# A change to a kernel

A Trainium2 kernel in raw Bass. Each change is traced through the code before it is run; then its result is given, and at the end why.

## The inputs

From the reference program:

~~~python
D_MODEL = 1024
BATCH = 1
SEQ = 1024
DEPTH = 1
CHUNK = 64
Q_BLOCK = 128
HEAD_DIM = D_MODEL // 16
NEG_INF = -1e30
H_A = 4
H_IDX = 4
D_IDX = HEAD_DIM // 2
TOPK_MAX = 256
H_B = 4
CONV_K = 4
H_C = 4
N_PREV_CHUNKS = 8
MAX_REL_PAST = 128
N_REL = CHUNK + MAX_REL_PAST
H_D = 4
DQ_D = HEAD_DIM // 2
W_A = H_A * HEAD_DIM
W_B = H_B * HEAD_DIM
W_C = H_C * HEAD_DIM
W_D = H_D * 2 * DQ_D
W_BRANCH = W_A
N_BRANCH = 4
COL_SIZES = (W_A, W_A, W_A, H_IDX * D_IDX, D_IDX, H_IDX,
             W_B, W_B, W_B, H_B, H_B, W_B,
             W_C, W_C, W_C,
             W_D, W_D, W_D)
C_IN = sum(COL_SIZES)
N_GROUPS = 4
EXPERTS_PER_GROUP = 8
N_EXPERTS = N_GROUPS * EXPERTS_PER_GROUP
TOP_K_INNER = 2
F_EXPERT = D_MODEL // 2
MOE_BLOCK = 128
kernel_name = 'hybrid_gated_dsa_mlstm_band_diffattn_hmoe'
_drawn_inputs = setup_inputs
def setup_inputs(seed: int = 0) -> dict:
    key = jax.random.key(seed)
    ks = jax.random.split(key, 24)
    f32 = jnp.float32
    nl = DEPTH
    def nrm(k, shape, scale):
        return jax.random.normal(k, shape, f32) * scale
    return {
        'x': nrm(ks[0], (BATCH, SEQ, D_MODEL), 1.0),
        'norm_mix_g': 1.0 + nrm(ks[1], (nl, D_MODEL), 0.01),
        'w_in': nrm(ks[2], (nl, D_MODEL, C_IN), D_MODEL ** -0.5),
        'conv_w': nrm(ks[3], (nl, CONV_K, 2 * W_B), CONV_K ** -0.5),
        'conv_b': nrm(ks[4], (nl, 2 * W_B), 0.01),
        'mlstm_i_bias': nrm(ks[5], (nl, H_B), 0.1),
        'mlstm_f_bias': jnp.linspace(3.0, 6.0, H_B, dtype=f32)[None, :] + nrm(ks[6], (nl, H_B), 0.1),
        'mlstm_norm_g': 1.0 + nrm(ks[7], (nl, W_B), 0.01),
        'relpos_bias': nrm(ks[8], (nl, H_C, N_REL), 0.1),
        'diff_lambda': nrm(ks[9], (nl, 4, DQ_D), 0.1),
        'diff_norm_g': 1.0 + nrm(ks[10], (nl, W_D), 0.01),
        'w_branch': nrm(ks[11], (nl, N_BRANCH, W_BRANCH, D_MODEL), W_BRANCH ** -0.5),
        'w_gate': nrm(ks[12], (nl, D_MODEL, N_BRANCH * D_MODEL), D_MODEL ** -0.5),
        'w_out': nrm(ks[13], (nl, D_MODEL, D_MODEL), (N_BRANCH * D_MODEL) ** -0.5),
        'norm_ffn_g': 1.0 + nrm(ks[14], (nl, D_MODEL), 0.01),
        'router_group_w': nrm(ks[15], (nl, D_MODEL, N_GROUPS), D_MODEL ** -0.5),
        'router_group_b': nrm(ks[16], (nl, N_GROUPS), 0.01),
        'router_expert_w': nrm(ks[17], (nl, D_MODEL, N_EXPERTS), D_MODEL ** -0.5),
        'router_expert_b': nrm(ks[18], (nl, N_EXPERTS), 0.01),
        'expert_w1': nrm(ks[19], (nl, N_EXPERTS, D_MODEL, F_EXPERT), D_MODEL ** -0.5),
        'expert_w3': nrm(ks[20], (nl, N_EXPERTS, D_MODEL, F_EXPERT), D_MODEL ** -0.5),
        'expert_w2': nrm(ks[21], (nl, N_EXPERTS, F_EXPERT, D_MODEL), F_EXPERT ** -0.5),
        'final_norm_g': 1.0 + nrm(ks[22], (D_MODEL,), 0.01),
    }
def setup_inputs(seed=0):
    import zlib
    import numpy as np
    out = dict(_drawn_inputs(seed))
    spreads = {}
    factors = {'norm_mix_g': 2.824,
     'conv_b': 27.349,
     'mlstm_i_bias': 64.0,
     'mlstm_norm_g': 45.869,
     'relpos_bias': 8.0,
     'diff_lambda': 4.0,
     'diff_norm_g': 27.688,
     'router_group_b': 31.801,
     'router_expert_b': 11.526,
     'final_norm_g': 31.862,
     'norm_ffn_g': 5.579}
    for name, (base, spread) in spreads.items():
        noise = np.random.default_rng([zlib.crc32(name.encode()), seed]).standard_normal(out[name].shape)
        drawn = base * np.exp(spread * noise) if base else spread * noise
        out[name] = jnp.asarray(drawn.astype(out[name].dtype))
    for name, factor in factors.items():
        out[name] = (out[name] * factor).astype(out[name].dtype)
    return out
~~~

## The kernel

This version passes the check below. Parts that the changes do not touch are left out, as marked.

~~~python
from contextlib import ExitStack
import concourse.bass as bass
from concourse import mybir
F32 = mybir.dt.float32
F32R = mybir.dt.float32r
I32 = mybir.dt.int32
U32 = mybir.dt.uint32
ALU = mybir.AluOpType
ACT = mybir.ActivationFunctionType
AX = mybir.AxisListType
P = 128
SEQ = 1024
DM = 1024
NT = SEQ // P
KC = DM // P
CH = 64
HD = 64
NH = 4
W = NH * HD
# ... lines 20 to 26 left out
GW = W + 3 * NH
# ... lines 28 to 31 left out
N_OV = (2 * SEQ - NE) // CAP
# ... lines 33 to 51 left out
    sem, count = chain
    def link(ins):
        count[0] += 1
        ins.then_inc(sem, 1)
        eng.wait_ge(sem, count[0])
    return link
def build(nc, a):
    ctx = ExitStack()
    with ctx:
# ... lines 61 to 65 left out
        def sem(name):
            return nc.alloc_semaphore(name=name)
# ... lines 68 to 73 left out
        s.sb, s.sem, s.dram = sb, sem, dram
        s.dve_chain, s.act_chain, s.pool_chain = ((sem(n), [0]) for n in ("dve_chain", "act_chain", "pool_chain"))
        s.psum = ctx.enter_context(nc.psum_tensor("psum", [P, 8, 512], F32))
        s.ident = sb("ident", [P, P], 204)
        s.h_hi, s.h_lo = sb("h_hi", [P, KC, SEQ], 0, F32R), sb("h_lo", [P, KC, SEQ], 32, F32R)
        s.q1, s.k1, s.v1 = sb("q1", [P, 2, SEQ], 64), sb("k1", [P, 2, SEQ], 72), sb("v1", [P, NT, W], 80)
# ... lines 80 to 137 left out
        s.sem = early_sem
        project(nc, a, s)
        attend(nc, a, s)
        s.sem = late_sem = sem
# ... lines 142 to 155 left out
        s.late = {n: sb("late_" + n, shape, at) for n, shape, at in (
# ... lines 157 to 177 left out
        s.sem = fresh_sem
        mix(nc, a, s)
        routing = route(nc, a, s)
        s.sem = late_sem
# ... lines 182 to 209 left out
def project(nc, a, s):
    sb, sem, psum = s.sb, s.sem, s.psum
    xs = sb("xs", [P, NT, DM], 64)
    w12, w12_lo = sb("w12", [P, KC, GW], 139.25), sb("w12_lo", [P, KC, GW], 139.25, F32R)
# ... lines 214 to 223 left out
    rstd = sb("rstd", [P, NT], 205.125)
    ssq = sb("ssq", [P, NT], 205.25)
    ifb = sb("ifb", [NH, 2], 205.375)
    conv = sb("conv", [P, 4, 5], 205.5)
    eps = sb("eps", [P, 1], 205.875)
    one = sb("one", [NH, 1], 205.9375)
    far = sb("far", [P, NH, 768], 122.75)
    rel = sb("rel", [P, NH, N_REL], 134.75)
    kt = sb("kt", [P, NT, W], 147.25)
    wts = [sb(f"wts{i}", [P, NH, P], 147.25 + 2 * i) for i in range(2)]
    o_sum = sb("o_sum", [P, NH, HD + 1], 151.25)
    vw = sb("vw", [P, NT - 1, NH, HD + 1], 155.25)
    state = sb("state", [P, NT - 1, NH, HD + 1], 163.25)
    ex = [sb(f"ex{i}", [P, NH, P], 187.25 + 2 * i) for i in range(2)]
    ends = sb("ends", [P, 2, NT, NH], 201.25)
    decay = sb("decay", [P, 3, NT, NH], 201.5)
    inv = sb("inv_b", [P, NH], 205)
    sq = sb("sq_b", [P, NT * NH, HD], 155.25)
    ms = sb("ms_b", [P, NT * NH], 205.5)
    squares_summed, roots = sem("squares_summed_b"), sem("roots_b")
    s.y_ready = sem("y_ready")
    negb = sb("negb", [P, NT, NH, P], 88.25)
    neg_out, neg_in = sem("neg_out"), sem("neg_in")
    s.gainB, s.gainD = sb("gainB", [P, W], 197.25), sb("gainD", [P, W], 198.25)
# ... lines 248 to 254 stand in the diff
    eps_ready, gain_in = sem("eps_ready"), sem("gain_in1")
    root_ready, normed = sem("root_ready"), sem("normed")
    xT_ready, h_high, h_low = sem("xT_ready"), sem("h_high"), sem("h_low")
    tok_ready, tok_taken = sem("tok_ready"), sem("tok_taken")
    gate_rows = sem("gate_rows")
    soft_ready, rows_done = sem("soft_ready"), sem("rows_done")
    idx_proj_taken = sem("idx_proj_taken")
    idx_ready, idx_taken, relu_used = sem("idx_ready"), sem("idx_taken"), sem("relu_used")
    gate_cols, gate_cols_taken = sem("gate_cols"), sem("gate_cols_taken")
    proj_taken = sem("proj_taken")
    conv_ready, sig_ready, conv_done = sem("conv_ready"), sem("sig_ready"), sem("conv_done")
    v_stored = [sem(f"v_stored{i}") for i in range(2)]
    tile_stored = [sem(f"tile_stored{i}") for i in range(2)]
    loads_in, o_ready, lam_ready = sem("loads_in"), sem("o_ready"), sem("lam_ready")
    s.gain_ready = gain_ready = sem("gain_ready")
    prep_ready, prep_taken = sem("prep_ready"), sem("prep_taken")
    step_ready, state_ready, b_arg = sem("step_ready"), sem("state_ready"), sem("b_arg")
    b_scores, b_exp, b_masked = sem("b_scores"), sem("b_exp"), sem("b_masked")
    b_weights, b_pv, b_normed = sem("b_weights"), sem("b_pv"), sem("b_normed")
    idx_blocks = list(range(2, NT))
    SPILLED = range(T_QC, T_QD)
    kept = {T_QB: s.q1, T_KB: s.k1, T_QD: s.q2, T_KD: s.k2}
    B_AT = T_QC + 2
    def heads_of(x):
        return x.rearrange("p (h d) -> p h d", d=HD + 1)
    def tile_home(i):
        first = i - i % 2
        return kept[first][:, i % 2, :]
    def spill_place(i):
        kind, slot = (0, i - T_QC) if i < T_QA else (1, i - T_QA)
        return s.spill[kind, :, slot * SEQ:(slot + 1) * SEQ]
    with nc.Block() as block:
        @block.sync
        def _(sp):
            for t in range(NT):
                sp.dma_start(xs[:, t, :], a["x"][t * P:(t + 1) * P, :]).then_inc(x_in[t], 16)
# ... lines 291 to 297 stand in the diff
            for i in range(2):
                s.load_w(sp, i)
            sp.dma_start(s.gainB[:, :], a["g_mlstm"].partition_broadcast(P)).then_inc(loads_in, 16)
            sp.dma_start(s.gainD[:, :], a["g_diff"].partition_broadcast(P)).then_inc(loads_in, 16)
            sp.dma_start(s.lam_in[:, :, :], a["lam"].partition_broadcast(P)).then_inc(loads_in, 16)
            sp.wait_ge(far_ready, 1)
            sp.dma_start(s.shifted, far[:, :, :]).then_inc(far_out, 16)
            sp.wait_ge(tok_ready, NT)
            sp.dma_start(wv[:, :, :], a["w_V"][0]).then_inc(wv_in, 16)
            for i in range(2):
                s.after_tile(sp, i)
                s.load_w(sp, i + 2)
            sp.wait_ge(tok_ready, 2 * NT)
            sp.dma_start(wv[:, :, :], a["w_V"][1]).then_inc(wv_in, 16)
            sp.wait_ge(rows_done, 1)
            sp.dma_start(s.negm_rows.rearrange("t h n -> h t n"), s.negm[:, :].rearrange("h (t n) -> h t n", n=P)
                         ).then_inc(neg_out, 16)
            for i in range(2, T_QC):
                s.after_tile(sp, i)
                s.load_w(sp, i + 2)
            for t in range(NT):
                sp.wait_ge(tok_taken, 2 * NT + t + 1)
                for kind in range(2):
                    at = 4 * SEQ + t * W
                    sp.dma_start(s.spill[1 - kind, :, at:at + W], v_buf[t % 2][:, kind * W:(kind + 1) * W]
# ... lines 323 to 337 left out
        def _(pool):
            pool.memset(eps[:, :], EPS).then_inc(eps_ready, 1)
# ... lines 340 to 349 left out
            pool.tensor_copy(far[:, :, 0:511], rel[:, :, 0:1].to_broadcast([P, NH, 511]))
            pool.tensor_copy(far[:, :, 511:511 + N_REL], rel[:, :, :])
            pool.tensor_copy(far[:, :, 511 + N_REL:768],
                             rel[:, :, N_REL - 1:N_REL].to_broadcast([P, NH, 768 - 511 - N_REL])).then_inc(far_ready, 1)
            pool.wait_ge(xT_ready, 2 * KC)
            pool.memset(s.vB[:, :, :, HD:HD + 1], 1.0).then_inc(const_ready, 1)
            pool.wait_ge(loads_in, 48)
            pool.wait_ge(o_ready, 1)
            for t in range(NT):
                ins = pool.tensor_tensor(s.oB[:, t, :], s.oB[:, t, :], s.gainB[:, :], ALU.mult)
            ins.then_inc(gain_ready, 1)
            pool.tensor_scalar(s.gainD[:, :], s.gainD[:, :], 0.8, 0.0, ALU.mult, ALU.add)
            for b in range(NT):
                pool.wait_ge(b_exp, b + 1)
                e = ex[b % 2][:, :, :]
                pool.affine_select(out=e, in_=e, compare_op=ALU.is_ge, fill=0.0, base=0,
                                   pattern=[[0, NH], [1, P]], channel_multiplier=-1).then_inc(b_masked, 1)
        @block.scalar
        def _(act):
            link = chained(act, s.act_chain)
            def h_out(t):
                for q in range(2):
                    act.wait_ge(xT_ready, 2 * t + q + 1)
                    nc.scalar.activation(s.h_hi[:, 4 * q:4 * q + 4, t * P:(t + 1) * P],
                                         psum[:, (2 * t + q) % 4, :].rearrange("p (c n) -> p c n", n=P),
                                         ACT.Copy).then_inc(h_high, 1)
            def tok_out(t):
                act.wait_ge(tok_ready, t + 1)
# ... lines 378 to 383 stand in the diff
                    nc.scalar.activation(relu[t % 2][:, :], xs[:, t, :], ACT.Square,
                                         accum_out=ssq[:, t:t + 1]).then_inc(squared, 1)
# ... lines 386 to 398 stand in the diff
                    s.split_high(act, 1)
                if t >= 4:
                    tok_out(t - 4)
            act.wait_ge(const_ready, 3)
            act.wait_ge(small_in, 32)
            act.wait_ge(tok_taken, NT)
            nc.scalar.activation(s.oB[:, :, :], s.oB[:, :, :], ACT.Sigmoid).then_inc(o_ready, 1)
            act.wait_ge(gate_rows, 2)
            link(nc.scalar.activation(rows[0][:, :], psum[0:NH, 4:6, :].rearrange("p a b -> p (a b)"),
                                      ACT.Identity, bias=ifb[:, 0:1]))
            link(nc.scalar.activation(rows[1][:, :], psum[0:NH, 6:8, :].rearrange("p a b -> p (a b)"),
                                      ACT.Identity, bias=ifb[:, 1:2]))
            link(nc.scalar.activation(rows[2][:, :], rows[1][:, :], ACT.Abs))
            link(nc.scalar.activation(rows[2][:, :], rows[2][:, :], ACT.Exp, scale=-1.0))
            nc.scalar.activation(rows[2][:, :], rows[2][:, :], ACT.Ln, bias=one[:, 0:1]).then_inc(soft_ready, 1)
            def v_high(c):
                act.wait_ge(wv_in, 16 * (c + 1))
                for q in range(4):
                    nc.scalar.activation(wv_hi[:, 2 * q:2 * q + 2, :], wv[:, 2 * q:2 * q + 2, :],
                                         ACT.Copy).then_inc(wv_high, 1)
            v_high(0)
            for n in range(4):
                s.after_tile(act, n // 2)
# ... lines 422 to 487 left out
            nc.scalar.activation(decay[:, :, :, :], decay[:, :, :, :], ACT.Exp).then_inc(prep_taken, 1)
            for i in range(T_QC, NTT):
                b = i - B_AT
                if 0 <= b < NT:
                    act.wait_ge(b_arg, b + 2)
                    nc.scalar.activation(ex[b % 2][:, :, :], ex[b % 2][:, :, :], ACT.Exp).then_inc(b_exp, 1)
                if b == NT:
                    act.wait_ge(squares_summed, 1)
                    nc.scalar.activation(ms[:, :], ms[:, :], ACT.Sqrt, bias=eps[:, 0:1],
# ... lines 497 to 501 left out
        def _(dve):
            link = chained(dve, s.dve_chain)
            def convolve(n):
                dve.wait_ge(proj_taken, n + 1)
                src, y = tile_home(T_QB + n), conv_y[n % 2][:, :]
                link(nc.vector.tensor_scalar(y, src, conv[:, n, 3:4], conv[:, n, 4:5], ALU.mult, ALU.add))
                for k in range(3):
                    d = 3 - k
                    ins = nc.vector.scalar_tensor_tensor(out=y[:, d:], in0=src[:, 0:SEQ - d],
                                                         scalar=conv[:, n, k:k + 1], in1=y[:, d:],
                                                         op0=ALU.mult, op1=ALU.add)
                    if k < 2:
                        link(ins)
                ins.then_inc(conv_ready, 1)
            def silu(n):
                dve.wait_ge(sig_ready, n + 1)
                nc.vector.tensor_tensor(tile_home(T_QB + n), conv_y[n % 2][:, :], relu[n % 2][:, :],
                                        ALU.mult).then_inc(conv_done, 1)
                dve.wait_ge(conv_done, n + 1)
            def h_rest(t):
                for q in range(2):
                    dve.wait_ge(h_high, 2 * t + q + 1)
                    toks = slice(t * P, (t + 1) * P)
                    nc.vector.tensor_tensor(s.h_lo[:, 4 * q:4 * q + 4, toks],
                                            psum[:, (2 * t + q) % 4, :].rearrange("p (c n) -> p c n", n=P),
# ... lines 527 to 546 stand in the diff
            def v_low(c):
                for q in range(4):
                    dve.wait_ge(wv_high, 4 * c + q + 1)
                    nc.vector.tensor_tensor(wv_lo[:, 2 * q:2 * q + 2, :], wv[:, 2 * q:2 * q + 2, :],
                                            wv_hi[:, 2 * q:2 * q + 2, :].bitcast(F32), ALU.subtract).then_inc(wv_low, 1)
            v_low(0)
            dve.wait_ge(soft_ready, 1)
            link(nc.vector.tensor_scalar(rows[1][:, :], rows[1][:, :], 0.0, None, ALU.min))
            link(nc.vector.tensor_tensor(rows[1][:, :], rows[1][:, :], rows[2][:, :], ALU.subtract))
            link(nc.vector.memset(rows[3][:, :], 1.0))
            link(nc.vector.tensor_tensor_scan(rows[2][:, :], rows[3][:, :], rows[1][:, :], 0.0,
                                              ALU.mult, ALU.add))
            link(nc.vector.tensor_tensor(rows[0][:, :], rows[0][:, :], rows[2][:, :], ALU.subtract))
            link(nc.vector.tensor_tensor_scan(rows[3][:, :], rows[0][:, :], rows[0][:, :], 0.0,
                                              ALU.max, ALU.max))
            link(nc.vector.tensor_scalar(s.negm[:, :], rows[3][:, :], -1.0, None, ALU.mult))
            nc.vector.tensor_tensor(rows[1][:, :], s.negm[:, :], rows[2][:, :],
                                    ALU.subtract).then_inc(rows_done, 1)
            s.split_low(dve, 2)
            dve.wait_ge(far_out, 16)
            n = 0
            for b in idx_blocks:
                wd = width(b)
                sc = s.sel[:, SEL_AT[b]:SEL_AT[b] + wd]
# ... lines 571 to 599 left out
                                                     op0=ALU.mult, op1=ALU.add, accum_out=s.lam[:, k:k + 1])
            ins.then_inc(lam_ready, 1)
            s.select(link, 34)
            dve.wait_ge(prep_ready, 1)
            link(nc.vector.tensor_copy(ends[:, :, :, :].rearrange("p k t h -> p (k t h)"),
                                       psum[:, 3, 0:2 * NT * NH]))
            link(nc.vector.memset(decay[:, 1:3, 0, :], 0.0))
            nc.vector.tensor_tensor(decay[:, 0, :, :], s.a_tok[:, :, :], ends[:, 0, :, :], ALU.add)
            nc.vector.tensor_tensor(decay[:, 1, 1:NT, :], ends[:, 1, 1:NT, :], ends[:, 0, 0:NT - 1, :],
                                    ALU.subtract)
            nc.vector.tensor_tensor(decay[:, 2, 1:NT, :], ends[:, 0, 1:NT, :], ends[:, 0, 0:NT - 1, :],
                                    ALU.subtract).then_inc(b_arg, 1)
            s.select(link, 8)
            def b_exponent(b):
                if b == 0:
                    dve.wait_ge(neg_in, 16)
                if b >= 2:
                    dve.wait_ge(b_weights, b - 1)
                link(nc.vector.tensor_tensor(ex[b % 2][:, :, :], negb[:, b, :, :],
                                             s.a_tok[:, b, :].unsqueeze(2).to_broadcast([P, NH, P]), ALU.add))
                nc.vector.tensor_scalar(ex[b % 2][:, :, :], ex[b % 2][:, :, :], 0.0, None,
                                        ALU.min).then_inc(b_arg, 1)
            def b_norm(b):
                dve.wait_ge(b_pv, b + 1)
# ... lines 624 to 633 stand in the diff
                link(nc.vector.tensor_tensor(inv[:, :], o[:, :, HD], s.enm[:, b, :], ALU.max))
                link(nc.vector.scalar_tensor_tensor(out=inv[:, :], in0=o[:, :, HD], scalar=-1.0,
                                                    in1=inv[:, :], op0=ALU.mult, op1=ALU.max))
                link(nc.vector.reciprocal(inv[:, :], inv[:, :]))
                nc.vector.tensor_tensor(
                    s.q1[:, :, b * P:(b + 1) * P].rearrange("p c (h d) -> p c h d", d=HD),
                    o[:, :, 0:HD].rearrange("p (c h) d -> p c h d", c=2),
                    inv[:, :].rearrange("p (c h) -> p c h", c=2).unsqueeze(3).to_broadcast([P, 2, 2, HD]),
                    ALU.mult).then_inc(b_normed, 1)
                dve.wait_ge(b_normed, b + 1)
            dve.wait_ge(prep_taken, NT // 2 + 1)
            nc.vector.tensor_tensor(vw[:, :, :, :], s.vB[:, 0:NT - 1, :, :],
                                    decay[:, 0, 0:NT - 1, :].unsqueeze(3).to_broadcast([P, NT - 1, NH, HD + 1]),
                                    ALU.mult).then_inc(state_ready, 1)
            s.split_low(dve, T_QC + 2)
            for b in range(NT - 1):
                dve.wait_ge(step_ready, b + 1)
                step = heads_of(psum[:, b % 4, 0:NH * (HD + 1)])
                if b:
                    link(nc.vector.tensor_tensor(state[:, b, :, :], state[:, b - 1, :, :],
                                                 decay[:, 2, b, :].unsqueeze(2).to_broadcast([P, NH, HD + 1]),
                                                 ALU.mult))
                    ins = nc.vector.tensor_tensor(state[:, b, :, :], state[:, b, :, :], step, ALU.add)
                else:
                    ins = nc.vector.tensor_copy(state[:, b, :, :], step)
# ... lines 659 to 662 left out
            for i in range(B_AT, NTT):
# ... lines 664 to 668 left out
                heads = s.q1[:, :, :].rearrange("p c (n d) -> p (c n) d", d=HD)
                if b == NT:
                    link(nc.vector.tensor_tensor(sq[:, :, :], heads, heads, ALU.mult))
                    nc.vector.tensor_reduce(out=ms[:, :], in_=sq[:, :, :], axis=AX.X, op=ALU.add
                                            ).then_inc(squares_summed, 1)
                s.split_low(dve, i + 1)
                if b < NT:
                    s.select(link, 5)
                elif b == NT:
                    dve.wait_ge(roots, 1)
                    link(nc.vector.reciprocal(ms[:, :], ms[:, :]))
                    link(nc.vector.tensor_tensor(heads, heads, ms[:, :].unsqueeze(2).to_broadcast([P, NT * NH, HD]),
                                                 ALU.mult))
                else:
                    dve.wait_ge(gain_ready, 1)
                    yy = s.q1[:, :, :].rearrange("p c (t n) -> p c t n", n=P)
                    nc.vector.tensor_tensor(yy, yy, s.oB[:, :, :].rearrange("p t (c n) -> p c t n", c=2),
                                            ALU.mult).then_inc(s.y_ready, 1)
                    dve.wait_ge(lam_ready, 2)
                    link(nc.vector.tensor_tensor(s.lam[:, 4:5], s.lam[:, 3:4], s.lam[:, 2:3], ALU.subtract))
                    link(nc.vector.tensor_scalar(s.lam[:, 4:5], s.lam[:, 4:5], -0.2, None, ALU.add))
                if b < NT:
                    dve.wait_ge(b_scores, 2 * b + 2)
# ... lines 692 to 701 stand in the diff
            pe.wait_ge(ident_ready, 2)
            def tok_part(n, bank, cols, w_hi, w_lo, first, count):
# ... lines 704 to 709 stand in the diff
                if first + count == 3 * KC:
                    ins.then_inc(tok_ready, 1)
            def turn(t):
                pe.wait_ge(normed, t + 1)
                for q in range(2):
                    n = 2 * t + q
                    if n >= 4:
                        pe.wait_ge(h_low, n - 3)
                    for c in range(4):
                        ins = nc.tensor.transpose(psum[:, n % 4, c * P:(c + 1) * P],
                                                  xs[:, t, (4 * q + c) * P:(4 * q + c + 1) * P], s.ident[:, :])
                    ins.then_inc(xT_ready, 1)
            turn(0)
            for t in range(NT):
# ... lines 724 to 730 stand in the diff
                tok_part(t, 4 + t % 4, GW, w12_hi, w12_lo, 0, 3 * KC)
            pe.wait_ge(tok_taken, NT)
            for g in range(2):
                for t in range(NT):
                    ins = nc.tensor.transpose(psum[0:NH, 4 + 2 * g + t // 4, (t % 4) * P:(t % 4 + 1) * P],
                                              s.g12[:, t, NH * (g + 1):NH * (g + 2)], s.ident[:, :])
                ins.then_inc(gate_rows, 1)
            def head(x, h, b):
                r = HD * (h % 2)
                return x[r:r + HD, h // 2, b * P:(b + 1) * P]
            def b_ends():
                pe.wait_ge(tok_taken, 3 * NT)
                for g in range(NH):
                    nc.tensor.matmul(psum[:, 3, g:NT * NH:NH], s.sel4[:, g, :], s.negm[:, P - 1:SEQ:P],
                                     start=True, stop=True)
                for t in range(NT):
                    ins = nc.tensor.transpose(psum[:, 3, (NT + t) * NH:(NT + t + 1) * NH],
                                              s.negm[:, t * P:(t + 1) * P], s.ident[0:NH, 0:NH])
                ins.then_inc(prep_ready, 1)
            def b_keys(n):
                if n == 0:
                    pe.wait_ge(conv_done, 4)
                if n >= 2:
                    pe.wait_ge(prep_taken, n - 1)
                for q in range(4):
                    b, c = 2 * n + q // 2, q % 2
                    ins = nc.tensor.transpose(psum[:, n % 2, q * P:(q + 1) * P],
                                              s.k1[:, c, b * P:(b + 1) * P], s.ident[:, :])
                ins.then_inc(prep_ready, 1)
            def b_step(b):
                pe.wait_ge(state_ready, max(1, b - 2))
                for c in range(2):
                    ins = nc.tensor.matmul(psum[:, b % 4, 2 * c * (HD + 1):2 * (c + 1) * (HD + 1)],
                                           kt[:, b, c * P:(c + 1) * P],
# ... lines 765 to 791 stand in the diff
                    pe.wait_ge(b_normed, b)
                for h in range(NH):
                    ins = nc.tensor.matmul(psum[:, 3, h * (HD + 1):(h + 1) * (HD + 1)],
                                           wts[b % 2][:, h, :], s.vB[:, b, h, :], start=True, stop=True)
                ins.then_inc(b_pv, 1)
            def b_part(i, p):
                b = i - B_AT
                if i == T_QC:
                    if p == 0:
                        b_ends()
                    elif p <= NT // 2:
                        b_keys(p - 1)
                elif i == T_QC + 1:
                    if 2 <= p < 5:
                        b_step(2 * p - 4)
                        b_step(2 * p - 3)
# ... lines 808 to 819 stand in the diff
                pe.wait_ge(s.w_low_done, i + 1)
                for h in range(2):
                    for k in range(KC):
                        at = h * KC + k - 1
                        if i >= T_QC and at >= 0 and at % 3 == 0 and at <= 12:
                            b_part(i, at // 3)
                        if i == T_QC + 1 and at == 14:
                            b_part(i, 5)
                        for r, (w, x) in enumerate(((s.w_hi[i % 2], s.h_hi), (s.w_hi[i % 2], s.h_lo),
                                                    (s.w_lo[i % 2], s.h_hi))):
                            ins = nc.tensor.matmul(psum[:, bank + h, :], w[:, k, :], x[:, k, h * 512:(h + 1) * 512],
                                                   start=(k == 0 and r == 0), stop=(k == KC - 1 and r == 2))
                ins.then_inc(s.w_used, 1)
            for i in range(2):
                tile(i, 2 * i)
            pe.wait_ge(idx_proj_taken, 4)
            pe.wait_ge(soft_ready, 1)
            n = 0
            for b in idx_blocks:
                wd = width(b)
                for h in range(0, NH, 2):
                    if n >= 2:
                        pe.wait_ge(idx_taken, n)
                    for c0 in range(0, wd, 512):
# ... lines 844 to 861 left out
            for g in range(2):
                for t in range(NT):
                    at = (g * NT + t) * NH
                    ins = nc.tensor.transpose(psum[:, 4, at:at + NH], rows[g][:, t * P:(t + 1) * P],
                                              s.ident[0:NH, 0:NH])
            ins.then_inc(gate_cols, 1)
            def proj(i):
                if i == T_QB:
                    pe.wait_ge(idx_taken, 24)
                elif i == T_QB + 1:
# ... lines 872 to 883 left out
def attend(nc, a, s):
    sb, sem, psum = s.sb, s.sem, s.psum
# ... lines 886 to 894 left out
    out_of = {"C": s.q1, "A": s.yA}
    q_of = {"B": s.q1, "D": s.q2, "C": s.q1, "A": s.q2}
    k_of = {"B": s.k1, "D": s.k2, "C": s.k1, "A": s.k2}
# ... lines 898 to 902 left out
    eps = sb("eps2", [P, 1], 205.875)
# ... lines 904 to 967 left out
    def by_head(x):
        return x.rearrange("p (c h) -> p c h", c=2).unsqueeze(3).to_broadcast([P, 2, 2, HD])
    with nc.Block() as block:
        @block.sync
        def _(sp):
            def bring(kind, done):
                n = "CA".index(kind)
                for dst, at in ((q_of[kind], 0), (k_of[kind], 2)):
                    sp.dma_start(dst[:, :, :].rearrange("p c n -> p (c n)"), s.spill[n, :, at * SEQ:(at + 2) * SEQ]
# ... lines 977 to 984 left out
            for k in range(2 * NGT):
# ... lines 986 to 991 left out
                if k in range(16, 30, 2):
                    at = NE + (k - 16) // 2 * N_OV // 7
                    sp.wait_ge(zeros_ready, 1)
                    sp.dma_start(s.ys[at * CAP:(at + N_OV // 7) * CAP, :].rearrange("(b p) n -> p b n", p=CAP),
                                 zeros[:, :].unsqueeze(1).to_broadcast([CAP, N_OV // 7, DM])).then_inc(zeros_stored, 16)
# ... lines 997 to 999 left out
                for n, at in ((0, 12), (1, 41)):
                    if k == at:
                        sp.wait_ge(pt_copied, copied_by["BD"[n]])
                        sp.dma_start(s.yT_back[n], k_of["BD"[n]][:, :, :]).then_inc(yT_stored, 16)
                    if k == at + 1:
# ... lines 1005 to 1019 left out
        def _(pool):
            link = chained(pool, s.pool_chain)
            pool.memset(eps[:, :], EPS).then_inc(aneg_ready, 1)
# ... lines 1023 to 1031 left out
        def _(act):
# ... lines 1033 to 1038 left out
            at, m = [0], [0]
            def copy_group():
                what, g0, ng, last = groups[at[0]]
                act.wait_ge(pt_ready, at[0] + 1)
                src = psum[:, 4 + at[0] % 2, 0:ng * P]
# ... lines 1044 to 1052 left out
                at[0] += 1
            def copy_strings():
                while at[0] < len(groups) and isinstance(groups[at[0]][0], str):
# ... lines 1056 to 1068 left out
            for u in range(NB + 1):
# ... lines 1070 to 1084 left out
                while u and (isinstance(groups[at[0]][0], str) or groups[at[0]][0] < u):
# ... lines 1086 to 1097 left out
            for u in range(NB, NU, 2):
                if u == NB + 6:
                    act.wait_ge(squares_summed, 1)
                    act.wait_ge(aneg_ready, 1)
                    nc.scalar.activation(ms[:, :], ms[:, :], ACT.Sqrt, bias=eps[:, 0:1],
# ... lines 1103 to 1123 left out
        def _(dve):
# ... lines 1125 to 1159 left out
            def masked(u):
# ... lines 1161 to 1167 left out
                elif b < 2:
# ... lines 1169 to 1181 left out
            def more(u):
# ... lines 1183 to 1186 left out
                elif u == NB + 3:
                    nc.vector.tensor_reduce(out=ms[:, :], in_=sq[:, :, :], axis=AX.X, op=ALU.add
                                            ).then_inc(squares_summed, 1)
                elif u == NB + 8:
                    dve.wait_ge(roots, 1)
                    link(nc.vector.reciprocal(ms[:, :], ms[:, :]))
                    link(nc.vector.tensor_tensor(heads, heads, ms[:, :].unsqueeze(2).to_broadcast([P, NT * NH, HD]),
                                                 ALU.mult))
                elif u == NB + 9:
                    yy = q_of["D"][:, :, :].rearrange("p c (t n) -> p c t n", n=P)
                    nc.vector.tensor_tensor(yy, yy, gainD[:, :].rearrange("p (c n) -> p c n", c=2).unsqueeze(2)
                                            .to_broadcast([P, 2, NT, P]), ALU.mult).then_inc(y_ready, 1)
# ... lines 1199 to 1227 left out
        def _(pe):
            def head(x, h, t0, n):
                r = HD * (h % 2)
                return x[r:r + HD, h // 2, t0 * P:(t0 + n) * P]
# ... lines 1232 to 1375 left out
def mix(nc, a, s):
    sb, sem, psum = s.sb, s.sem, s.psum
    order = "BDCA"
    raw = {"A": s.yA, "B": s.yT_again[0], "C": s.q1, "D": s.yT_again[1]}
# ... lines 1380 to 1545 left out
def route(nc, a, s):
    sb, sem, psum = s.sb, s.sem, s.psum
# ... lines 1548 to 1554 left out
    eps = sb("eps4", [P, 1], 201.625)
# ... lines 1556 to 1569 left out
    both, cum = sb("r_both", [P, NT, NE], 180), sb("r_cum", [P, NT, NE], 181)
# ... lines 1571 to 1608 left out
    def gpsimd(pool):
        link = chained(pool, s.pool_chain)
        pool.memset(eps[:, :], EPS).then_inc(const_ready, 1)
# ... lines 1612 to 1635 left out
    def scalar(act):
        def root(t):
            act.wait_ge(summed, t + 1)
            nc.scalar.activation(rms[:, t:t + 1], ssq[:, t:t + 1], ACT.Sqrt, bias=eps[:, 0:1],
# ... lines 1640 to 1666 left out
    def vector(dve):
        link = chained(dve, s.dve_chain)
# ... lines 1669 to 1695 left out
        def choose(t):
# ... lines 1697 to 1709 left out
            link(nc.vector.tensor_tensor(e1[:, :].rearrange("p (g e) -> p g e", g=NG),
                                         lge.rearrange("p (g e) -> p g e", g=NG),
                                         og[:, :].unsqueeze(2).to_broadcast([P, NG, EG]), ALU.add))
# ... lines 1713 to 1721 left out
            elif t == NT - 1:
# ... lines 1723 to 1729 left out
            ins = nc.vector.tensor_tensor(g_d[:, t, :], lgg, col(0).to_broadcast([P, NG]), ALU.subtract)
# ... lines 1731 to 1735 left out
        def place(n, t0, t1):
# ... lines 1737 to 1743 left out
            for k in range(2):
                ins = nc.vector.tensor_tensor(hot_c[:, k, t0:t1, :],
                                              iota_c[:, :].unsqueeze(1).to_broadcast([P, t1 - t0, CAP]),
                                              asg[:, 0, k, t0:t1].unsqueeze(2).to_broadcast([P, t1 - t0, CAP]),
                                              ALU.is_equal)
            ins.then_inc(hot_ready, 1)
        def numbers(t0, t1):
            for k in range(2):
                ins = nc.vector.tensor_tensor(picked[:, k, t0:t1, :], hot[:, k, t0:t1, :],
                                              iota_e[:, :].unsqueeze(1).to_broadcast([P, t1 - t0, NE]), ALU.mult)
# ... lines 1754 to 1757 left out
        nc.vector.tensor_tensor(rw[:, :, :], rw[:, :, :],
                                gain_col[:, :].unsqueeze(2).to_broadcast([P, KC, NG + NE]), ALU.mult
# ... lines 1760 to 1788 left out
        link(nc.vector.tensor_reduce(out=v[:, 2, :], in_=g_e[:, :, :], axis=AX.X, op=ALU.add))
# ... lines 1790 to 1801 left out
    def tensor(pe):
        def positions(t0, t1):
            at = psum[:, 7, t0 * NE:t1 * NE]
            nc.tensor.matmul(at, triu[:, :], both[:, t0:t1, :].rearrange("p t e -> p (t e)"), start=True, stop=False)
            nc.tensor.matmul(at, ones[:, :], cum[:, t0:t1, :].rearrange("p t e -> p (t e)"), start=False,
# ... lines 1807 to 1880 left out
def experts(nc, a, s):
    sb, sem, psum = s.sb, s.sem, s.psum
# ... lines 1883 to 1913 left out
    UP, Y = 4, 6
    def up_bank(i, j):
        return Y if isinstance(i, int) and (i, j) == (0, 0) else UP
    Y_END = 0
# ... lines 1918 to 1945 left out
    def y_banks(end=False):
        at = Y_END if end else Y
        return psum[0:CAP, at:at + 2, :]
# ... lines 1949 to 1956 left out
    def overflow(eng, body, before=None):
# ... lines 1958 to 2209 left out
    def vector(dve):
        def glu(half, value, at=UP):
            nc.vector.tensor_tensor(act_[:, :], psum[0:CAP, at, :], act_[:, :], ALU.mult).then_inc(half, 1)
            dve.wait_ge(half, value)
            return nc.vector.tensor_tensor(hid[:, :], psum[0:CAP, at + 1, :], act_[:, :], ALU.mult)
# ... lines 2215 to 2232 left out
        link = chained(dve, s.dve_chain)
        def line(r):
            return asg[:, r, :, :].rearrange("p k t -> p (k t)")
        def blocks_of_experts():
            dve.wait_ge(s.late_ready, 1)
            link(nc.vector.tensor_tensor(many[:, :, :], s.totals[:, :].unsqueeze(2).to_broadcast([P, NE, MORE]),
                                         late["steps"][:, :].unsqueeze(1).to_broadcast([P, NE, MORE]), ALU.is_gt))
# ... lines 2240 to 2242 left out
            nc.vector.tensor_copy(s.ov_i[:, 1, :], cnt[0:1, 2, NE - 1:NE].to_broadcast([1, N_OV])
# ... lines 2244 to 2246 left out
            link(nc.vector.tensor_tensor(some, line(0).unsqueeze(2).to_broadcast([P, 2 * NT, MORE]),
                                         late["steps"][:, :].unsqueeze(1).to_broadcast([P, 2 * NT, MORE]),
# ... lines 2249 to 2254 left out
            link(nc.vector.tensor_tensor(hot2[:, :, :], late["e"][:, :].unsqueeze(1).to_broadcast(every),
                                         line(1).unsqueeze(2).to_broadcast(every), ALU.is_equal))
# ... lines 2257 to 2293 left out
        link(nc.vector.tensor_tensor(picked2[:, :, :], hot2[:, :, :],
                                     cnt[:, 0, :].unsqueeze(1).to_broadcast(every), ALU.mult))
        link(nc.vector.tensor_reduce(out=line(2), in_=picked2[:, :, :], axis=AX.X, op=ALU.add))
        link(nc.vector.scalar_tensor_tensor(out=line(5), in0=line(3), scalar=float(NE - 1), in1=line(2),
                                            op0=ALU.add, op1=ALU.add))
# ... lines 2299 to 2301 left out
        link(nc.vector.scalar_tensor_tensor(out=line(7), in0=line(5), scalar=float(CAP), in1=line(4),
                                            op0=ALU.mult, op1=ALU.add))
        nc.vector.tensor_copy(s.row_of[:, :], line(7)).then_inc(s.rows_set, 1)
        some = [1, N_OV, NE]
        link(nc.vector.tensor_tensor(cmpj[:, :, :], late["b"][0:1, 0:N_OV].unsqueeze(2).to_broadcast(some),
                                     cnt[0:1, 2, :].unsqueeze(1).to_broadcast(some), ALU.is_ge))
        link(nc.vector.tensor_reduce(out=s.ov_f[:, 0, :], in_=cmpj[:, :, :], axis=AX.X, op=ALU.add))
        link(nc.vector.tensor_scalar(s.ov_f[:, 0, :], s.ov_f[:, 0, :], float(NE - 1), None, ALU.min))
        nc.vector.tensor_copy(s.ov_i[:, 0, :], s.ov_f[:, 0, :]).then_inc(ov_table, 1)
        def before():
            dve.wait_ge(a_used, 4 * NE)
            nc.vector.tensor_tensor(over_c[:, :, :], late["c"][:, :].unsqueeze(1).to_broadcast([P, 2 * NT, CAP]),
                                    line(4).unsqueeze(2).to_broadcast([P, 2 * NT, CAP]), ALU.is_equal)
            wide = [P, 2 * NT, N_OV + 1]
            nc.vector.tensor_tensor(over_b[:, :, :],
                                    late["b"][:, NE:NE + N_OV + 1].unsqueeze(1).to_broadcast(wide),
                                    line(5).unsqueeze(2).to_broadcast(wide), ALU.is_equal).then_inc(over_hot, 1)
            dve.wait_ge(over_hot, 1)
            for k in range(2):
                mine = slice(k * NT, (k + 1) * NT)
                ins = nc.vector.tensor_tensor(over_b[:, mine, :], over_b[:, mine, :].bitcast(F32),
                                              late["tok"][:, :].unsqueeze(2).to_broadcast([P, NT, N_OV + 1]),
# ... lines 2324 to 2332 left out
def combine(nc, a, s):
    sb, sem = s.sb, s.sem
# ... lines 2335 to 2338 left out
    ssq, rms, eps = sb("ssq6", [P, NT], 203.75), sb("rms6", [P, NT], 203.78125), sb("eps6", [P, 1], 203.8125)
# ... lines 2340 to 2352 left out
    def gpsimd(pool):
        pool.memset(eps[:, :], EPS).then_inc(eps_set, 1)
# ... lines 2355 to 2361 left out
    def scalar(act):
        act.wait_ge(eps_set, 1)
        for t in range(NT):
# ... lines 2365 to 2370 left out
            nc.scalar.activation(rms[:, t:t + 1], ssq[:, t:t + 1], ACT.Sqrt, bias=eps[:, 0:1],
                                 scale=1.0 / DM).then_inc(rooted, 1)
    def vector(dve):
        link = chained(dve, s.dve_chain)
# ... lines 2375 to 2392 left out
def laid_out(i):
# ... lines 2394 to 2397 left out
    col, at = {}, 0
    for n, z in sizes.items():
        col[n] = w[:, :, at:at + z]
        at += z
# ... lines 2402 to 2404 left out
    out = {
# ... lines 2406 to 2425 left out
        "w_gates12": cat("ob", "wi", "ib", "fb"),
# ... lines 2427 to 2443 left out
~~~

## The check

Each version is built for the chip and then run in the instruction-level simulator with its race detector on. The run must end, and the outputs must be finite and agree with the reference within bounds. A version can fail by a data race, a semaphore race, a deadlock, NaN or inf, wrong values, a read of memory that it has not written, or a refusal by the build. The simulator fills memory that was never written with NaN and refuses most reads of bytes that still belong to an earlier tile. The race detector takes semaphore waits and drains, with what follows from them, as order. Queue order serves between TensorE's matmuls and transposes, except in the row-tile case below; on another engine it does not order a compute instruction's write after an earlier compute instruction's read, whatever the distance. It also counts as data races, when nothing orders them, two engines on one PSUM bank and 32-partition quadrant, reads included; two matmuls from different row tiles of one tiling mode into one bank and quadrant; and two Pool instructions in which different Q7 cores both read or both write the same 16 partitions, the cores being counted from each operand's start partition. A wait on an engine's compute instruction covers its earlier compute instructions. Most reads of SBUF or PSUM bytes last written under another tensor's name are refused, padding included.

## Change 1, to the kernel above

~~~diff
--- before.py
+++ after.py
@@ -248,7 +248,7 @@
     s.lam_in, s.lam = sb("lam_in", [P, 4, DI], 199.25), sb("lam", [P, 8], 204.875)
     x_in = s.x_in
     small_in, rel_in, far_ready, far_out = sem("small_in"), sem("rel_in"), sem("far_ready"), sem("far_out")
-    w12_in, w12_high, w12_low = sem("w12_in"), sem("w12_high"), sem("w12_low")
+    w12_in, w12_high, w12_low = [sem(f"w12_in{q}") for q in range(2)], sem("w12_high"), sem("w12_low")
     wv_in, wv_high, wv_low = sem("wv_in"), sem("wv_high"), sem("wv_low")
     ident_ready, const_ready = sem("ident_ready"), sem("const_ready")
     squared = s.squared
@@ -291,7 +291,9 @@
                 if t == 0:
                     sp.dma_start(gain[:, :], a["g_mix"].partition_broadcast(P)).then_inc(gain_in, 16)
                 if t == 1:
-                    sp.dma_start(w12[:, :, :], a["w_gates12"]).then_inc(w12_in, 16)
+                    for q in range(2):
+                        sp.dma_start(w12[:, 4 * q:4 * q + 4, :], a["w_gates12"][:, 4 * q:4 * q + 4, :]
+                                     ).then_inc(w12_in[q], 16)
             sp.dma_start(ifb[:, :], a["if_bias"]).then_inc(small_in, 16)
             sp.dma_start(conv[:, :, :], a["conv"]).then_inc(small_in, 16)
             sp.dma_start(rel[:, :, :], a["rel"].partition_broadcast(P)).then_inc(rel_in, 16)
@@ -378,6 +380,7 @@
                 nc.scalar.activation(s.g12[:, t, :], psum[:, 4 + t % 4, W:GW], ACT.Copy)
                 nc.scalar.activation(s.oB[:, t, :], psum[:, 4 + t % 4, 0:W], ACT.Copy).then_inc(tok_taken, 1)
             act.wait_ge(eps_ready, 1)
+            link(nc.scalar.activation(rstd[:, NT - 1:NT], eps[:, 0:1], ACT.Sqrt))
             for t in range(NT + 4):
                 if t < NT:
                     act.wait_ge(x_in[t], 16)
@@ -386,13 +389,13 @@
                     act.wait_ge(squared, t + 1)
                     nc.scalar.activation(rstd[:, t:t + 1], ssq[:, t:t + 1], ACT.Sqrt, bias=eps[:, 0:1],
                                          scale=1.0 / DM).then_inc(root_ready, 1)
+                if 1 <= t < NT + 1:
+                    h_out(t - 1)
                 if t == 1:
-                    act.wait_ge(w12_in, 16)
                     for q in range(2):
+                        act.wait_ge(w12_in[q], 16)
                         nc.scalar.activation(w12_hi[:, 4 * q:4 * q + 4, :], w12[:, 4 * q:4 * q + 4, :],
                                              ACT.Copy).then_inc(w12_high, 1)
-                if 2 <= t < NT + 2:
-                    h_out(t - 2)
                 if t == NT:
                     s.split_high(act, 0)
                 if t == NT + 1:
@@ -527,20 +530,20 @@
                                             s.h_hi[:, 4 * q:4 * q + 4, toks].bitcast(F32),
                                             ALU.subtract).then_inc(h_low, 1)
             dve.wait_ge(gain_in, 16)
-            for t in range(NT + 2):
+            for t in range(NT + 1):
                 if t < NT:
                     dve.wait_ge(root_ready, t + 1)
                     link(nc.vector.reciprocal(rstd[:, t:t + 1], rstd[:, t:t + 1]))
                     nc.vector.scalar_tensor_tensor(out=xs[:, t, :], in0=xs[:, t, :], scalar=rstd[:, t:t + 1],
                                                    in1=gain[:, :], op0=ALU.mult, op1=ALU.mult).then_inc(normed, 1)
+                if t:
+                    h_rest(t - 1)
                 if t == 1:
                     for q in range(2):
                         dve.wait_ge(w12_high, q + 1)
                         nc.vector.tensor_tensor(w12_lo[:, 4 * q:4 * q + 4, :], w12[:, 4 * q:4 * q + 4, :],
                                                 w12_hi[:, 4 * q:4 * q + 4, :].bitcast(F32),
                                                 ALU.subtract).then_inc(w12_low, 1)
-                if t >= 2:
-                    h_rest(t - 2)
             dve.wait_ge(small_in, 32)
             s.split_low(dve, 0)
             s.split_low(dve, 1)
@@ -624,10 +627,12 @@
                 o = o_sum[:, :, :]
                 own = heads_of(psum[:, 3, 0:NH * (HD + 1)])
                 if b:
-                    link(nc.vector.scalar_tensor_tensor(
-                        out=o, in0=heads_of(psum[:, 2, 0:NH * (HD + 1)]), scalar=HD ** -0.5,
-                        in1=decay[:, 1, b, :].unsqueeze(2).to_broadcast([P, NH, HD + 1]),
-                        op0=ALU.mult, op1=ALU.mult))
+                    for r in range(2):
+                        ins = nc.vector.scalar_tensor_tensor(
+                            out=o_sum[:, r:NH:2, :], in0=heads_of(psum[:, r, 2 * P:2 * P + 2 * (HD + 1)]),
+                            scalar=HD ** -0.5, in1=decay[:, 1, b, r:NH:2].unsqueeze(2).to_broadcast([P, 2, HD + 1]),
+                            op0=ALU.mult, op1=ALU.mult)
+                    link(ins)
                     link(nc.vector.tensor_tensor(o, o, own, ALU.add))
                 else:
                     o = own
@@ -692,10 +697,12 @@
                     dve.wait_ge(b_masked, b + 1)
                     if b >= 2:
                         dve.wait_ge(b_pv, b - 1)
-                    nc.vector.scalar_tensor_tensor(out=wts[b % 2][:, :, :].rearrange("p h n -> p (h n)"),
-                                                   in0=psum[:, 1, :], scalar=HD ** -0.5,
-                                                   in1=ex[b % 2][:, :, :].rearrange("p h n -> p (h n)"),
-                                                   op0=ALU.mult, op1=ALU.mult).then_inc(b_weights, 1)
+                    for r in range(2):
+                        ins = nc.vector.scalar_tensor_tensor(
+                            out=wts[b % 2][:, r:NH:2, :],
+                            in0=psum[:, r, 0:2 * P].rearrange("p (j n) -> p j n", n=P), scalar=HD ** -0.5,
+                            in1=ex[b % 2][:, r:NH:2, :], op0=ALU.mult, op1=ALU.mult)
+                    ins.then_inc(b_weights, 1)
                 s.select(link, 6 if b < NT else 2)
         @block.tensor
         def _(pe):
@@ -704,6 +711,8 @@
                 t = n % NT
                 for i in range(first, first + count):
                     k, r = i // 3, i % 3
+                    if n == 0 and k == KC // 2 and r == 0:
+                        pe.wait_ge(w12_low, 2)
                     x, w = ((s.h_hi, w_hi), (s.h_hi, w_lo), (s.h_lo, w_hi))[r]
                     ins = nc.tensor.matmul(psum[:, bank, 0:cols], x[:, k, t * P:(t + 1) * P], w[:, k, 0:cols],
                                            start=(i == 0), stop=(i == 3 * KC - 1))
@@ -724,7 +733,7 @@
                 if t + 1 < NT:
                     turn(t + 1)
                 if t == 0:
-                    pe.wait_ge(w12_low, 2)
+                    pe.wait_ge(w12_low, 1)
                 pe.wait_ge(h_low, 2 * t + 2)
                 if t >= 4:
                     pe.wait_ge(tok_taken, t - 3)
@@ -765,27 +774,22 @@
                                            vw[:, b, 2 * c:2 * c + 2, :].rearrange("p h d -> p (h d)"),
                                            start=True, stop=True)
                 ins.then_inc(step_ready, 1)
-            def b_score(b, odd):
-                if odd:
-                    pe.wait_ge(b_scores, 2 * b + 1)
-                elif b:
+            def b_score(b):
+                if b:
                     pe.wait_ge(b_weights, b)
                 else:
                     pe.wait_ge(state_ready, NT)
-                for h in (odd, odd + 2):
-                    ins = nc.tensor.matmul(psum[:, 1, h * P:(h + 1) * P], head(s.k1, h, b), head(s.q1, h, b),
-                                           start=True, stop=True)
-                ins.then_inc(b_scores, 1)
-            def b_off(b, odd):
-                if odd:
-                    pe.wait_ge(step_ready, NT - 1 + b)
-                else:
-                    pe.wait_ge(b_normed, b)
-                for h in (odd, odd + 2):
-                    ins = nc.tensor.matmul(psum[:, 2, h * (HD + 1):(h + 1) * (HD + 1)], head(s.q1, h, b),
-                                           state[HD * odd:HD * odd + HD, b - 1, h, :], start=True, stop=True)
-                if not odd:
-                    ins.then_inc(step_ready, 1)
+                for h in range(NH):
+                    ins = nc.tensor.matmul(psum[:, h % 2, h // 2 * P:(h // 2 + 1) * P], head(s.k1, h, b),
+                                           head(s.q1, h, b), start=True, stop=True)
+                    if h >= 2:
+                        ins.then_inc(b_scores, 1)
+            def b_off(b):
+                pe.wait_ge(b_normed, b)
+                for h in range(NH):
+                    odd, at = h % 2, 2 * P + h // 2 * (HD + 1)
+                    nc.tensor.matmul(psum[:, odd, at:at + HD + 1], head(s.q1, h, b),
+                                     state[HD * odd:HD * odd + HD, b - 1, h, :], start=True, stop=True)
             def b_own(b):
                 pe.wait_ge(b_weights, b + 1)
                 if b:
@@ -808,12 +812,10 @@
                     elif p == 5:
                         b_step(6)
                 elif 0 <= b < NT:
-                    if p == 0:
-                        b_score(b, 0)
-                    elif p == 1:
-                        b_score(b, 1)
-                    elif p < 4 and b:
-                        b_off(b, p - 2)
+                    if p == 1:
+                        b_score(b)
+                        if b:
+                            b_off(b)
                     elif p == 4:
                         b_own(b)
             def tile(i, bank):
~~~

### Trace

1. The diff in order.
 - `w12_in` becomes two semaphores, and the `w12` load becomes two DMAs of 4 chunks each.
 - ScalarE gains a linked Sqrt from `eps` into `rstd[:, 7]`.
 - `h_out` moves from `t - 2` to `t - 1`, ahead of the `w12` split, which now waits per half.
 - On VectorE `h_rest` moves to `t - 1`, and its loop has NT + 1 trips.
 - `b_norm` reads the off-block product from banks 0 and 1, columns 256 to 385, instead of bank 2.
 - The `wts` product reads banks 0 and 1, columns 0 to 255, instead of bank 1.
 - TensorE waits `w12_low` 1, then 2 at k = 4 of the first `tok_part`.
 - `b_score` and `b_off` each become one call over four heads, even heads in bank 0 and odd heads in bank 1. `b_part` calls both at p == 1.

2. Split load. `w12[:, 0:4, :]` increments `w12_in0` and `w12[:, 4:8, :]` increments `w12_in1`, 16 each. ScalarE waits 16 on each before reading that half. `w12_lo` shares the address 139.25, but half 0 ends at 4·268·4 = 4288 bytes, so the VectorE write of half 0 cannot touch half 1, which the second DMA may still be filling. One semaphore per DMA means a full 16 is that transfer's own, as the Trainium skill's DMA page asks. This part holds.

3. First use on TensorE. Trip t = 0 waits `w12_low` 1, and k = 0 to 3 read half 0. At k = 4, r = 0, n = 0, `pe.wait_ge(w12_low, 2)` precedes the first matmul on half 1. Later trips have n > 0 and follow that wait on the same engine.

4. The extra Sqrt. Is `eps` written? `act.wait_ge(eps_ready, 1)` stands directly before. It writes column 7 of `rstd`, and the chain wait precedes the real write at t = 7. VectorE reads column 7 only after `root_ready` 8.

5. Can the earlier `h_out` deadlock?
 - ScalarE t = 1 raises `root_ready` to 2, then waits `xT_ready` 1 and 2 from `turn(0)`, which needs only `normed` 1 from VectorE trip 0.
 - VectorE trip 1 gives `normed` 2, runs `h_rest(0)` on `h_high` 1 and 2, then splits `w12`, whose `w12_high` follows on ScalarE.
 - At t = 3, `h_out(2)` needs `turn(2)`, behind `tok_part(0)`, which needs `w12_low` 2 and `h_low` 2, both from VectorE trip 1.
 - At t = 8, `h_out(7)` needs `turn(7)`, behind `tok_part(5)`, which waits `tok_taken` 2, given by `tok_out(1)` at t = 5.
 - VectorE trip 8 runs `h_rest(7)`, so all eight are covered. No cycle appears.

6. Transpose banks. `turn` writes bank n % 4 after `h_low` n − 3. For n = 4 that is the VectorE read of bank 0 in `h_rest(0)`, itself after the ScalarE read through `h_high`. The order survives.

7. Row tiles. Even heads read partitions 0 to 63, odd heads 64 to 127. The PSUM page of the Trainium skill says different row tiles may not write one bank at the same time. `psum[:, h % 2, ...]` keeps one row tile per bank in `b_score`, and `b_off` uses `odd = h % 2` likewise. Each product is a single start/stop matmul, so bits cleared by a neighbour's start lose no sum. The removed odd/even waits are not needed for this purpose.

8. Counts and shapes. `b_scores` rises at h = 2 and h = 3, two per block, so the VectorE wait 2b + 2 requires the whole block. Score columns are 2·128 = 256; off columns are 256 + 2·65 = 386, below 512. The operands of both new VectorE loops are [P, 2, 65] and [P, 2, 128], each with one PSUM input. `step_ready` loses its off-block increments together with their printed wait; the seven from `b_step` remain for `dve.wait_ge(step_ready, b + 1)`.

9. Entry to the phase. `b_score(0)` waits `state_ready` 8: one from `vw`, seven from the state steps. Steps 4 and 5 used banks 0 and 1 and have been read by then.

10. What orders `b_off(b)` against VectorE's `wts(b)` read? Take b = 1. TensorE: wait `b_weights` 1, four scores into banks 0 and 1, `b_scores` 3 and 4; then `pe.wait_ge(b_normed, 1)` and four more matmuls into columns 256 up of the same banks. VectorE: wait `b_scores` 4, `b_masked` 2, then read banks 0 and 1 columns 0 to 255. The wait for 4 covers the scores, not the later `b_off`.

11. Could `b_normed` 1 come after the `wts(1)` read and so close it? `b_normed` b is raised by `b_norm(b - 1)`. Its call site is in left-out lines. The loop from `heads = ...` to `s.select(link, 6 if b < NT else 2)` is printed without a `b_norm` call, and at b == NT the squares need every block normed, which puts the call in the lines above `heads`. Thus `b_norm(0)` precedes `wts(1)` in its trip, and `b_normed` 1 says nothing of that read. VectorE's read and the TensorE write stay unordered in one bank over all four quadrants. The columns are disjoint, but the PSUM page says a different address in one bank and quadrant still collides. Earlier the off-block product had bank 2 to itself.

12. The other direction. `b_score(2)` waits only `b_weights` 2, raised by `wts(1)`. `b_norm(1)` comes afterwards on VectorE and reads columns 256 to 385 of banks 0 and 1, released by `b_pv` 2. Does TensorE wait for that read before new scores? `b_normed` 2 is waited only in `b_off(2)`, after the `b_score(2)` matmuls. So a second unordered pair exists, repeated up to b = 7.

13. The middle trip b = 4 has the same pairs: `b_off(4)` with `wts(4)`, and `b_score(5)` with `b_norm(4)`. At b = 0 there is no `b_off`, so the first conflict falls at b = 1.

14. Weighing. The early-phase changes are ordered. The bank sharing leaves two TensorE/VectorE pairs with no semaphore between them, independent of the schedule for a detector that works from waits. Values may still be right since columns are disjoint, and no hang was found. The forecast is a data race in the form of a PSUM bank conflict.

Verdict before the run: it fails with a data race (chance of passing: 5 in 100).

### Result

The version failed with a data race.

~~~text
PsumBankConflict: PSUM bank conflict (core 0): DVE READ(psum) and the earlier PE WRITE(psum) both use PSUM bank 0, partitions 0-31, and nothing orders them: the earlier instruction is PE instruction #1213 and engine DVE is only synchronized with PE instructions through #1210.
Prior Instruction I-2878 :  PE Matmult out=[dt.float32@psum_set+321:[[4096, 128], [1, 65]]] in=[dt.float32@state_113_set+130:[[1820, 64], [1, 65]], dt.float32@q1_52_set+1152:[[2048, 64], [1, 128]]] start_tensor_calc=True stop_tensor_calc=True tile_size=(64, 128) tile_position=(0, 0) 
Current Instruction I-1225 : DVE TensorScalarPtr wait:S[b_masked]>=2 out=[dt.float32@wts1_110_set:[[512, 128], [256, 2], [1, 128]]] in=[dt.float32@psum_set:[[4096, 128], [1, 256]], 0.125, dt.float32@ex1_115_set:[[512, 128], [256, 2], [1, 128]]] op0=AluOpType.mult reverse0=False op1=AluOpType.mult reverse1=False apply_transpose=False is_tensor_scalar_addr=False is_scalar_tensor_tensor=True is_tensor_tensor_scan=False negate_second_output=False 
~~~

## Trying a fix

Step 11 found it: PE #1213, at column 321 = 256 + 65, is head 2 of `b_off(1)`; DVE, waiting `b_masked` 2, is `wts(1)`, ordered only through score #1210. A repair must take off-block products out of score banks, which also removes step 12's pair.

~~~diff
--- before.py
+++ after.py
@@ -630,5 +630,6 @@
                     for r in range(2):
                         ins = nc.vector.scalar_tensor_tensor(
-                            out=o_sum[:, r:NH:2, :], in0=heads_of(psum[:, r, 2 * P:2 * P + 2 * (HD + 1)]),
+                            out=o_sum[:, r:NH:2, :],
+                            in0=heads_of(psum[:, 2 + r, NH * (HD + 1):(NH + 2) * (HD + 1)]),
                             scalar=HD ** -0.5, in1=decay[:, 1, b, r:NH:2].unsqueeze(2).to_broadcast([P, 2, HD + 1]),
                             op0=ALU.mult, op1=ALU.mult)
@@ -788,6 +789,6 @@
                 pe.wait_ge(b_normed, b)
                 for h in range(NH):
-                    odd, at = h % 2, 2 * P + h // 2 * (HD + 1)
-                    nc.tensor.matmul(psum[:, odd, at:at + HD + 1], head(s.q1, h, b),
+                    odd, at = h % 2, (NH + h // 2) * (HD + 1)
+                    nc.tensor.matmul(psum[:, 2 + odd, at:at + HD + 1], head(s.q1, h, b),
                                      state[HD * odd:HD * odd + HD, b - 1, h, :], start=True, stop=True)
             def b_own(b):
~~~

Banks 2 and 3 are written for block b after `b_normed` b and read after `b_pv` b + 1; banks 0 and 1 hold only scores, guarded by `b_scores` and `b_weights`. Columns 260 to 389 miss the own product at 0 to 259. Even and odd heads keep separate banks. The new risk is bank 3, where odd off-block matmuls precede full-row `b_own` ones in queue order only; these differ in tiling mode, so a pass is likely. Chance of passing: 88 in 100.

The patched version passed the check.

The pass shows that the race detector reported no unordered pair in banks 0 to 3 on the paths that ran; the patched version was not run on a chip. The banks that `proj` gives to `tile` in this phase stand in left-out lines, so that banks 2 and 3 are free of projection tiles rests on the pass, not on printed code. The patch cures the fault with no added wait, and both calls stay at `p == 1`. It gives up only the packing into two banks; all four are now used. The cause says a repair "must take off-block products out of score banks", but waits ordering both pairs would also do.

## Why change 1 failed

The rule is the check's: two engines on one PSUM bank and 32-partition quadrant need an order, reads included, even where the columns are disjoint. Before the change the off product had bank 2 and the scores bank 1, so neither read could meet the other product's writes. The PSUM page gives a hardware error and mostly wrong data for the reader, so a chip is exposed whenever the accesses overlap.

The trace in hindsight. One detail is false: step 12 says that `b_normed` 2 is waited only in `b_off(2)`, but the printed `pe.wait_ge(b_normed, b)` in `b_own` waits it too. That wait comes later still, so the step's second pair stands. Steps 10 and 11 decided the case. Step 11 places `b_norm` in left-out lines by inference; the result is consistent with it, since the write of `b_off(1)`, which waits `b_normed` 1, ran before the read. Step 9 also leans on a left-out increment of `state_ready`. Step 12's second pair, `b_score(2)` against the read in `b_norm(1)`, was not reached by the message; the patched version lacks it, because `b_norm` no longer reads banks 0 and 1. The early-phase changes of steps 2 to 6 stand in the patched version too, which passed.

To carry over. When a change packs two matmul products into one PSUM bank, check each read by another engine against every write to that bank in a quadrant they share: either the read waits for the write, or the write waits for the read, even where the columns are disjoint.
